# A change to a kernel

A Trainium2 kernel in Tile. Each change is traced through the code before it is run; then its result is given, and at the end why.

## The inputs

From the reference program:

~~~python
D_MODEL = 1024
BATCH = 1
SEQ = 256
DEPTH = 2
N_MIXERS = 2
N_A_LAYERS = (DEPTH + N_MIXERS - 1) // N_MIXERS
N_B_LAYERS = DEPTH // N_MIXERS
HG_HEADS = 8
HG_DK = D_MODEL // HG_HEADS
HG_DV = D_MODEL // HG_HEADS
HG_CHUNK = 128
LRU_WIDTH = D_MODEL
LRU_BLOCKS = 4
LRU_BW = LRU_WIDTH // LRU_BLOCKS
CONV_W = 4
CONV_LEFT = 2
LRU_C = 8.0
PEER_HEADS = 8
PEER_NKEYS = 128
PEER_NEXPERTS = PEER_NKEYS * PEER_NKEYS
PEER_DQ = 256
PEER_TOPK = 16
PEER_BLOCK = 128
EPS = 1e-6
kernel_name = "hybrid_hgrn2_rglru_peer_encoder"
_drawn_inputs = setup_inputs
def setup_inputs(seed: int = 0) -> dict:
    key = jax.random.key(seed)
    ks = iter(jax.random.split(key, 32))
    D = D_MODEL
    def nrm(shape, scale):
        return jax.random.normal(next(ks), shape, jnp.float32) * scale
    x = nrm((BATCH, SEQ, D), 1.0)
    c = nrm((BATCH, D), 1.0)
    w_ada = nrm((DEPTH, D, 6 * D), 0.5 * D ** -0.5)
    b_ada = nrm((DEPTH, 6 * D), 0.02)
    norm_g = 1.0 + nrm((DEPTH, 2, D), 0.02)
    hg_w_in = nrm((N_A_LAYERS, D, 5 * D), D ** -0.5)
    hg_lb = nrm((N_A_LAYERS, D), 1.0)
    hg_norm_g = 1.0 + nrm((N_A_LAYERS, D), 0.02)
    hg_w_out = nrm((N_A_LAYERS, D, D), D ** -0.5)
    lru_w_in = nrm((N_B_LAYERS, D, 2 * LRU_WIDTH), D ** -0.5)
    lru_conv_w = nrm((N_B_LAYERS, CONV_W, LRU_WIDTH), 0.5)
    lru_conv_b = nrm((N_B_LAYERS, LRU_WIDTH), 0.02)
    lru_w_a = nrm((N_B_LAYERS, 2, LRU_BLOCKS, LRU_BW, LRU_BW), LRU_BW ** -0.5)
    lru_b_a = nrm((N_B_LAYERS, 2, LRU_WIDTH), 0.02)
    lru_w_x = nrm((N_B_LAYERS, 2, LRU_BLOCKS, LRU_BW, LRU_BW), LRU_BW ** -0.5)
    lru_b_x = nrm((N_B_LAYERS, 2, LRU_WIDTH), 0.02)
    a_c = jax.random.uniform(next(ks), (N_B_LAYERS, 2, LRU_WIDTH), jnp.float32, 0.9, 0.999)
    a_base = a_c ** (1.0 / LRU_C)
    lru_lam = jnp.log(a_base) - jnp.log1p(-a_base)
    lru_w_out = nrm((N_B_LAYERS, LRU_WIDTH, D), LRU_WIDTH ** -0.5)
    peer_w_q = nrm((DEPTH, D, PEER_HEADS * PEER_DQ), D ** -0.5)
    peer_keys = nrm((DEPTH, PEER_HEADS, 2, PEER_NKEYS, PEER_DQ // 2), (PEER_DQ // 2) ** -0.5)
    peer_u = nrm((DEPTH, PEER_NEXPERTS, D), D ** -0.5)
    peer_v = nrm((DEPTH, PEER_NEXPERTS, D), PEER_HEADS ** -0.5)
    final_g = 1.0 + nrm((D,), 0.02)
    return {"x": x, "c": c, "w_ada": w_ada, "b_ada": b_ada, "norm_g": norm_g,
            "hg_w_in": hg_w_in, "hg_lb": hg_lb, "hg_norm_g": hg_norm_g, "hg_w_out": hg_w_out,
            "lru_w_in": lru_w_in, "lru_conv_w": lru_conv_w, "lru_conv_b": lru_conv_b,
            "lru_w_a": lru_w_a, "lru_b_a": lru_b_a, "lru_w_x": lru_w_x, "lru_b_x": lru_b_x,
            "lru_lam": lru_lam, "lru_w_out": lru_w_out,
            "peer_w_q": peer_w_q, "peer_keys": peer_keys, "peer_u": peer_u, "peer_v": peer_v,
            "final_g": final_g}
def setup_inputs(seed=0):
    import zlib
    import numpy as np
    out = dict(_drawn_inputs(seed))
    spreads = {}
    factors = {'norm_g': 3.158,
     'hg_norm_g': 8.0,
     'lru_b_a': 49.589,
     'lru_b_x': 32.997,
     'final_g': 7.848,
     'lru_conv_b': 3.549}
    for name, (base, spread) in spreads.items():
        noise = np.random.default_rng([zlib.crc32(name.encode()), seed]).standard_normal(out[name].shape)
        drawn = base * np.exp(spread * noise) if base else spread * noise
        out[name] = __import__('jax').numpy.asarray(drawn.astype(out[name].dtype))
    for name, factor in factors.items():
        out[name] = (out[name] * factor).astype(out[name].dtype)
    return out
~~~

## The kernel

This version passes the check below. Parts that the changes do not touch are left out, as marked.

~~~python
from contextlib import ExitStack
import numpy as np
import concourse.bacc as bacc
import concourse.bass as bass
import concourse.tile as tile
from concourse import mybir
from concourse._compat import with_exitstack
from concourse.bass_utils import run_bass_kernel_spmd
F32 = mybir.dt.float32
F32R = mybir.dt.float32r
F16 = mybir.dt.float16
U32 = mybir.dt.uint32
I32 = mybir.dt.int32
AF = mybir.ActivationFunctionType
OP = mybir.AluOpType
AX = mybir.AxisListType
P = 128
D = 1024
S = 256
# ... lines 20 to 26 stand in the diff
NEG = -3.0e38
TREE = 2.6
FULL = {1, 2}
ADAS = '100301002000001'
# ... lines 31 to 49 stand in the diff
for _n, _w in (("c", 8), ("b_ada", 96), ("norm_g", 32), ("hg_lb", 8), ("hg_norm_g", 8),
               ("conv_w", 32), ("conv_b", 8), ("b_a", 16), ("b_x", 16), ("lam", 16)):
    SM[_n] = (_o, _o + _w)
    _o += _w
# ... lines 54 to 60 stand in the diff
STARTS = [16, 24, 29, 33, 36, 38, 40, 42, 43, 44, 45, 46, 47, 48, 49]
def rows(n):
    return 16 // (n + 1)
@with_exitstack
def body(ctx, tc, A, out):
    nc = tc.nc
    pool = ctx.enter_context(tc.tile_pool(name="sb", bufs=1))
    psp = ctx.enter_context(tc.tile_pool(name="ps", bufs=1, space=bass.MemoryType.PSUM))
    ctx.enter_context(tc.manual_schedule())
# ... lines 70 to 76 stand in the diff
    co = pool.tile([P, NCONST], F32, name="consts")
    mod = pool.tile([P, 2, 48], F32, name="mod")
    PS = psp.tile([P, 8, 512], F32, name="psum")
    def sv(n):
        a, b = SM[n]
        return sm[:, a:b]
    def cv(n):
        a, b = CO[n]
        return co[:, a:b]
    ident = cv("ident")
    iota = cv("iota")
    def at(v):
# ... lines 89 to 95 stand in the diff
    nc.sync.dma_start(XT, A["xt"].rearrange("p (k t) -> p k t", k=KD))
    nc.sync.dma_start(sm, A["smalls"])
    order = []
    def peer_v(i, g):
        return A["peer_v"][i, g]
    ada = [[("ada", i, s) for s in range(24)] for i in range(2)]
    order += [it for k in range(KD) for it in (("mix", k), ("hg_k", k))]
    def weave(xs, ys, start, every, many=1):
        zs, ys = [], list(ys)
        for n, x_ in enumerate(xs):
            zs.append(x_)
            for _ in range(many):
                if n >= start and (n - start) % every == 0 and ys:
                    zs.append(ys.pop(0))
        assert not ys
        return zs
    order += [("hg_s", 0)] + ada[0][8:8 + ADA_OPEN]
    rest0 = ada[0][8 + ADA_OPEN:20]
    for n, it in enumerate([("hg_s", s) for s in range(1, 4)] + [("hg_v", s) for s in range(4)] +
                           [("hg_s", 4 + s) for s in range(4)] + [("hg_o", s) for s in range(4)]):
        order.append(it)
# ... lines 117 to 150 stand in the diff
            return peer_v(it[1], it[2])
        if k == "ada":
            return A["w_ada"][it[1], it[2]]
        if k == "wq":
# ... lines 155 to 174 stand in the diff
    def take(kind):
        n = st["taken"]
        assert order[n][0] == kind, (order[n], kind)
        assert n < st["issued"], (n, order[n])
        st["taken"] += 1
        return n, AR[:, at(held[n])]
    def free(n):
        del held[n]
        pump()
    def reserve(*slabs):
        for z in slabs:
            if z in allowed:
                allowed.remove(z)
    def release(*slabs):
        for z in slabs:
            assert z not in allowed
            allowed.append(z)
        pump()
    def idle(*slabs):
        for z in slabs:
            assert z not in held.values() and z not in allowed, (z, held, st)
    queue = []
    sides = []
    wsn = [0]
    credit = [0.0]
    def side(budget):
        credit[0] += budget
        while sides and credit[0] > 0:
            try:
                cost = next(sides[0])
            except StopIteration:
                sides.pop(0)
                continue
            credit[0] -= cost
        if not sides:
            credit[0] = 0.0
    def drain_sides():
        while sides:
            side(1e9)
    def settle(gen):
        while gen in sides:
            side(1.0)
# ... lines 217 to 252 left out
    def lin_full(kind, o_of, post, cost, hf):
        n, raw = take(kind)
        for half in range(2):
# ... lines 256 to 262 left out
    def lin_slab(kind, o_of, post, cost=0.0, hf=None):
        n, raw = take(kind)
        rh = lambda k: H[:, 0, k, :]
        rl = lambda k: H[:, 1, k, :]
        for half in range(2):
            box = {}
            def prep(half=half, box=box):
                hi, lo = split(raw[:, half * 1024:(half + 1) * 1024])
                box["w"] = (lambda k: hi[:, k * P:(k + 1) * P], lambda k: lo[:, k * P:(k + 1) * P])
                if half == 1:
                    free(n)
            def mm(half=half, box=box):
                mm3(o_of(half), box["w"], (rh, rl), KD)
            push(prep, mm, (lambda half=half: post(half)), cost)
    def lin_pair(kind, bank, post):
        n, raw = take(kind)
        ws = []
        def prep():
            for half in range(2):
                ws.append(split(raw[:, half * 1024:(half + 1) * 1024]))
            free(n)
        def mm():
            for r, a in ((0, 0), (0, 1), (1, 0)):
                for k in range(KD):
                    for half in range(2):
                        PE.matmul(PS[:, bank, half * S:half * S + S], ws[half][a][:, k * P:(k + 1) * P], H[:, r, k],
# ... lines 289 to 299 stand in the diff
            PE.matmul(PS[:, bank + k // 4, k % 4 * P:(k % 4 + 1) * P], ones, diag[:, k % 2], start=True, stop=True)
            if k % 2:
                yield 0.8
    cs = pool.tile([P, KD], F32, name="cond")
    def cond_copy(bank):
        ACT.activation(cb.rearrange("p (a d) -> p a d", a=2), PS[:, bank:bank + 2], AF.Copy)
    def load_cond(bank):
        yield from row_bcast(cs, bank)
        cond_copy(bank)
    def ada_slab():
        n, raw = take("ada")
        i, s = order[n][1:]
        for m in range(2):
            col = 2 * s + m
            r_ = raw[:, m * 1024:(m + 1) * 1024]
            V.scalar_tensor_tensor(r_, r_, 1.0, cb, op0=OP.mult, op1=OP.mult, accum_out=mod[:, i, col:col + 1])
        free(n)
        if s % 4 == 3:
            c0 = 2 * (s - 3)
            V.tensor_tensor(mod[:, i, c0:c0 + 8], mod[:, i, c0:c0 + 8],
                            sv("b_ada")[:, i * 48 + c0:i * 48 + c0 + 8], op=OP.add)
            if c0 == 40:
                V.tensor_scalar(mod[:, i, c0:c0 + 8], mod[:, i, c0:c0 + 8], 1.0 / GS16, None, op0=OP.mult)
    def weaved():
        while st["taken"] < len(order) and order[st["taken"]][0] == "ada":
            ada_slab()
# ... lines 326 to 332 stand in the diff
        ACT.activation(dst[:parts], PS[:parts, bank, :S], AF.Sqrt, bias=epst[:parts, 0:1])
        V.reciprocal(dst[:parts], dst[:parts])
    def square_acc(k, sq, bank):
        q3 = slab(sq).rearrange("p (k t) -> p k t", k=KD)
        ACT.activation(q3[:, k], XT[:, k], AF.Square)
        PE.matmul(PS[:, bank, :S], ones, q3[:, k], start=k == 0, stop=k == KD - 1)
    def norm_h(i, which, s_h, bank):
# ... lines 340 to 342 left out
        h3 = slab(s_h).rearrange("p (k t) -> p k t", k=KD)
        V.scalar_tensor_tensor(gsc, sc, 1.0, sv("norm_g")[:, g0:g0 + 8], op0=OP.add, op1=OP.mult)
        rsqrt_mean(bank, rinv)
        for k in range(KD):
            V.scalar_tensor_tensor(h3[:, k], XT[:, k], gsc[:, k:k + 1], rinv, op0=OP.mult, op1=OP.mult)
            ACT.activation(H[:, 0, k], h3[:, k], AF.Identity, bias=sh[:, k:k + 1])
        for k in range(KD):
            V.scalar_tensor_tensor(H[:, 1, k], h3[:, k], sh[:, k:k + 1], H[:, 0, k], op0=OP.add, op1=OP.subtract)
# ... lines 351 to 365 left out
    def out_proj(kind, h_of, half0, gate, sq):
        def wout(s, cost):
            n, raw = take(kind)
# ... lines 369 to 393 left out
    def softplus():
        spt = SC[:, 0:128].rearrange("p (a b) -> p a b", a=8)
        u, z, z2, w, sp, t0 = (spt[:, n] for n in range(6))
        lam = sv("lam")
        ACT.activation(u, lam, AF.Abs)
        ACT.activation(u, u, AF.Exp, scale=-1.0)
        yield 1.0
        V.tensor_scalar(t0, u, 2.0, None, op0=OP.add)
        V.reciprocal(t0, t0)
        V.tensor_tensor(z, u, t0, op=OP.mult)
        V.tensor_tensor(z2, z, z, op=OP.mult)
        V.memset(w, 1.0 / 21.0)
        for n in range(9, -1, -1):
            V.tensor_tensor(w, w, z2, op=OP.mult)
            yield 0.2
            V.tensor_scalar(w, w, 1.0 / (2 * n + 1), None, op0=OP.add)
            yield 0.2
        V.tensor_tensor(w, w, z, op=OP.mult)
        V.tensor_scalar(t0, lam, -1.0, 0.0, op0=OP.mult, op1=OP.max)
        V.scalar_tensor_tensor(sp, w, 2.0, t0, op0=OP.mult, op1=OP.add)
        V.tensor_scalar(m8, sp, -LRU_C, None, op0=OP.mult)
        yield 0.2
    def hgrn2():
        MSK, QS, HF, VS, GS, ATS = 0, 1, 2, 3, 4, 5
        grp = [(7, 8, 9), (10, 11, 12)]
        msk = slab(MSK)[:, :7 * P].bitcast(I32).rearrange("p (l t) -> p l t", l=7)
        bh = slab(MSK)[:8, 7 * P:15 * P].rearrange("p (h t) -> p h t", h=8)
        eh = cv("eh").rearrange("p (h m) -> p h m", h=8)
# ... lines 422 to 431 left out
        hf = slab(HF).rearrange("p (h t) -> p h t", h=8)
        def opening():
            ng = sv("norm_g")
            def modulation(k):
                n, raw = take("mix")
# ... lines 437 to 449 left out
            w_ = 1024
            while w_ >= S:
                V.tensor_tensor(q2[:, 0:w_], q2[:, 0:w_], q2[:, w_:2 * w_], op=OP.add)
                w_ //= 2
            PE.matmul(PS[:, 7, :S], ones, q2[:, 0:S], start=True, stop=True)
            sqrt_table()
            ACT.activation(rinv, PS[:, 7, :S], AF.Sqrt, bias=epst[:, 0:1])
# ... lines 457 to 459 left out
            V.tensor_scalar(gsc, sv("b_ada")[:, 8:16], 1.0, None, op0=OP.add)
            V.reciprocal(rinv, rinv)
            for k in range(KD):
                sh, sc = mod[:, 0, k:k + 1], mod[:, 0, 8 + k:9 + k]
                V.tensor_scalar(sc, sc, gsc[:, k:k + 1], ng[:, k:k + 1], op0=OP.add, op1=OP.mult)
                V.tensor_tensor(sh, sh, sv("b_ada")[:, k:k + 1], op=OP.add)
                V.scalar_tensor_tensor(hf[:, k], XT[:, k], sc, rinv, op0=OP.mult, op1=OP.mult)
                ACT.activation(hf[:, k], hf[:, k], AF.Identity, bias=sh)
                ACT.activation(H[:, 0, k], hf[:, k], AF.Copy)
# ... lines 469 to 475 stand in the diff
                next(nxt, None)
                V.tensor_tensor(H[:, 1, k], hf[:, k], H[:, 0, k], op=OP.subtract)
                if k not in RAWK:
                    ws.append(split(raw[:, 1024:2048]))
                for _ in nxt:
                    pass
                sets = ((0, 0), (0, 1), (1, 0))
                for half in (1, 0):
                    steps = [(r_, a, z) for r_, a in sets for z in range(8)]
                    if half and k in RAWK:
                        for z in range(8):
                            PE.matmul(PS[:, 4 + z // 2, z % 2 * S:z % 2 * S + S],
                                      raw[:, (8 + z) * P:(9 + z) * P], hf[:, k],
                                      start=k == 0 and z % 2 == 0, stop=k == KD - 1, skip_group_check=True)
                        continue
                    if k == KD - 1:
                        steps = [(r_, a, z) for y in range(0, 8, 2) for r_, a in sets for z in (y, y + 1)]
                    for r_, a, z in steps:
                        PE.matmul(PS[:, 4 * half + z // 2, z % 2 * S:z % 2 * S + S],
                                  ws[half][a][:, z * P:(z + 1) * P], H[:, r_, k],
# ... lines 496 to 508 left out
        def proj_post(part, g, s, b, bare=False):
# ... lines 510 to 519 left out
            for z in range(2):
                ACT.activation(PP[:, l0 + z, d], PP[:, l0 + z, d], AF.Identity,
                               scale=oml[:, h0 + z:h0 + z + 1], bias=lb[:, h0 + z:h0 + z + 1])
# ... lines 523 to 541 left out
        def tree(g):
            QQ, KK, PP = views(g)
            h0 = 4 * g
            tb = [0]
# ... lines 546 to 606 left out
        for part, g, s, b in ((1, 0, 0, 4), (0, 0, 0, 0), (0, 0, 1, 1), (1, 0, 1, 5),
                              (2, 0, 0, 6), (2, 0, 1, 7), (0, 1, 0, 2), (0, 1, 1, 3)):
# ... lines 609 to 616 left out
        for part, s in ((1, 1), (2, 0), (2, 1)):
# ... lines 618 to 620 left out
        def heads(g):
            for pr in (2 * g, 2 * g + 1):
# ... lines 623 to 628 left out
                pv = PS[:, b].rearrange("p (m t) -> p m t", m=2)
# ... lines 630 to 646 left out
        def gated(g):
            dst = H2 if g == 0 else H[:, :, 4:8]
# ... lines 649 to 657 left out
        for s in range(4):
            n, raw = take("hg_v")
# ... lines 660 to 665 left out
            def mm(half, b=b, box=box):
                hi, lo = box[half]
                for tb in range(2):
                    o = PS[:, b, tb * S:(tb + 1) * S]
                    ts = slice(tb * P, (tb + 1) * P)
                    for z in range(4):
                        k = half * 4 + z
                        zs = slice(z * S, (z + 1) * S)
# ... lines 674 to 676 left out
                    for z in range(4):
                        k = half * 4 + z
                        zs = slice(z * S, (z + 1) * S)
# ... lines 680 to 710 left out
        def last():
            drain_sides()
# ... lines 713 to 721 left out
    def rglru():
# ... lines 723 to 731 left out
        def win(s, cost=0.0):
            b = 6 + s % 2
            def post(half):
                if half == 0:
                    return
                pv = PS[:, b].rearrange("p (m t) -> p m t", m=2)
# ... lines 738 to 756 left out
        def gate(n, cost=0.0):
            ni, raw = take("gate")
            for which in range(2):
# ... lines 760 to 769 left out
                def post(which=which, b0=b0):
                    bias = sv("b_x") if which else sv("b_a")
                    dst = gi[n] if which else tt[n]
                    for o in range(2):
                        for d in range(2):
                            c = 8 * d + 2 * n + o
                            ACT.activation(dst[:, o, d], PS[:, b0 + o, d * S:(d + 1) * S], AF.Sigmoid,
                                           bias=bias[:, c:c + 1])
                            if which == 0:
                                V.tensor_scalar(tt[n][:, o, d], tt[n][:, o, d], m8[:, c:c + 1], None, op0=OP.mult)
                    if which:
# ... lines 781 to 783 left out
                        if n % 2:
                            sides.append(recur((n - 1, n)))
                push(None, mm, post, cost)
        rev = lambda x, d: x[:, slice(None) if d == 0 else slice(None, None, -1)]
        def recur(ns):
# ... lines 789 to 794 left out
            for n in ns:
                V.scalar_tensor_tensor(ig[n], al[n], 1.0, ig[n], op0=OP.add, op1=OP.mult)
                yield 1.2
                V.tensor_tensor(gi[n], gi[n], ig[n], op=OP.mult)
                yield 1.2
                for k in range(2):
                    for d in range(2):
                        V.tensor_tensor_scan(rev(ig[n][:, k, d], d), rev(al[n][:, k, d], d), rev(gi[n][:, k, d], d),
                                             0.0, op0=OP.mult, op1=OP.add)
# ... lines 804 to 810 stand in the diff
                ACT.activation(halves[kh][:, 0, 2 * n - 4 * kh:2 * n - 4 * kh + 2], tt[n][:, :, 0], AF.Copy)
                yield 0.6
            for n in (2 * kh, 2 * kh + 1):
                ks = slice(2 * n - 4 * kh, 2 * n - 4 * kh + 2)
                V.tensor_tensor(halves[kh][:, 1, ks], tt[n][:, :, 0], halves[kh][:, 0, ks], op=OP.subtract)
# ... lines 816 to 831 left out
        wout = out_proj("lru_o", lambda kh: halves[kh], low, mod[:, 1, 16:24], 8)
        for s in range(2):
            wout(s, C_LRU)
        def last():
            drain_sides()
            yield
        first(lambda: wout(2, 0), last())
        weaved()
        wout(3, 0)
        weaved()
# ... lines 842 to 854 stand in the diff
        idle(8, 9, 10, 11, 12)
        qT = slabs(8, 2).rearrange("p a (m t) -> p (a m) t", m=8)
        keys = slab(10).rearrange("p (m t) -> p m t", m=16)
        nc.sync.dma_start(keys, A["keys"][i].rearrange("p (m t) -> p m t", m=16))
# ... lines 859 to 870 left out
        ri1, ri2, rj = (W12[:, 1024 + n * P:1024 + (n + 1) * P].rearrange("p (m z) -> p m z", m=8) for n in range(3))
# ... lines 872 to 874 left out
        def wq(s):
            b = s % 2
            def post(half):
                if half == 1:
                    ACT.activation(qT[:, 2 * s:2 * s + 2], PS[:, b].rearrange("p (m t) -> p m t", m=2), AF.Copy)
            if s == 0:
                lin_pair("wq", b, post)
# ... lines 882 to 887 stand in the diff
            wq(s)
            weaved()
        def top16(val, idx, xs, ws):
            n = range(len(xs))
            for m in n:
                V.max(val[m][:, 0:8], xs[m])
            for m in n:
                V.max_index(idx[m][:, 0:8], val[m][:, 0:8], xs[m])
            yield
            for m in n:
                V.match_replace(ws[m], val[m][:, 0:8], xs[m], NEG)
# ... lines 899 to 904 left out
        def routing():
            for tb in range(2):
# ... lines 907 to 913 left out
                ts = tsb[:, tb * 8:tb * 8 + 8]
# ... lines 915 to 922 left out
                for r in range(5):
                    w_ = rows(r)
# ... lines 925 to 934 left out
                for h in range(0, 8, 4):
                    for _ in top16([ts[:, h + m] for m in range(4)], [pu[:, h + m] for m in range(4)],
# ... lines 937 to 939 left out
                V.tensor_tensor(df, f4[:, :, 0, 1:16], f4[:, :, 0, 0:15], op=OP.subtract)
                for z in range(4):
                    hs = slice(2 * z, 2 * z + 2)
                    flat = lambda a: a[:, hs].rearrange("p m z -> p (m z)")
                    over = lambda a, n: a[:, None, :].to_broadcast([P, 32, n])
# ... lines 945 to 947 left out
                    V.tensor_tensor(g3, flat(pf)[:, :, None].to_broadcast([P, 32, 15]), over(cv("thr"), 15), op=OP.is_ge)
                    V.tensor_tensor(wb, g3, over(cv("dst"), 15), op=OP.mult)
                    yield 1.2
                    V.tensor_reduce(flat(rj), wb, axis=AX.X, op=OP.add)
                    V.tensor_tensor(flat(rj), flat(pf), flat(rj), op=OP.subtract)
                    V.tensor_tensor(g4, g4, df[:, hs, None, :].to_broadcast([P, 2, 16, 15]), op=OP.mult)
                    yield 1.2
                    V.tensor_reduce(flat(ri1), g3, axis=AX.X, op=OP.add)
# ... lines 956 to 962 stand in the diff
                    yield 1.2
                yield 3.0
                tt = slice(tb * P, (tb + 1) * P)
                for n, (r_, t_) in enumerate(((ri1, T1), (ri2, T2))):
                    PE.transpose(PS[:, 2, n * P:(n + 1) * P], r_.rearrange("p m z -> p (m z)"), ident)
                yield 3.0
                for n, t_ in enumerate((T1, T2)):
                    ACT.activation(t_[:, tt], PS[:, 2, n * P:(n + 1) * P], AF.Copy, scale=-1.0)
                yield 0.2
            ge = rr.rearrange("p a (m z) -> p (a m) z", z=16)
            V.tensor_tensor(ge, tsb, tsb[:, :, 0:1].to_broadcast([P, 16, 16]), op=OP.subtract)
# ... lines 974 to 976 left out
            V.tensor_reduce(rs, ge, axis=AX.X, op=OP.add)
            V.reciprocal(rs, rs)
            V.tensor_tensor(ge, ge, rs[:, :, None].to_broadcast([P, 16, 16]), op=OP.mult)
            yield 3.0
            for tb in range(2):
                PE.transpose(PS[:, 3, tb * P:(tb + 1) * P], rr[:, tb], ident)
            yield 3.0
            g_ = PS[:, 3, 0:S]
            rf = tsb.rearrange("p m z -> p (m z)")
            ACT.activation(TG[:, 0], g_, AF.Copy, scale=GS16)
            V.scalar_tensor_tensor(TG[:, 1], g_, GS16, TG[:, 0], op0=OP.mult, op1=OP.subtract)
# ... lines 988 to 994 stand in the diff
        s1n = [0]
        def s1(cost):
            n = st["taken"]
            g = order[n][2]
            b = s1n[0] % 2
            s1n[0] += 1
# ... lines 1001 to 1052 stand in the diff
            g = order[n][2]
            if g == 63 and i == 1:
                boxes = []
# ... lines 1056 to 1062 stand in the diff
                    free(n)
                def mm():
                    for tb in range(2):
                        for dh in range(2):
                            for z, (w_, r_) in enumerate(boxes):
                                for a, v_ in ((0, 0), (1, 0), (0, 1)):
                                    PE.matmul(PS[:, 4 + 2 * tb + dh], w_[:, a, tb * P:(tb + 1) * P],
                                              r_[v_][:, dh * 512:(dh + 1) * 512], start=False,
                                              stop=(z, a, v_) == (1, 0, 1), skip_group_check=True)
                push(prep, mm, None, cost)
                return
            for half in range(2):
                j = 2 * g + half
                box = {}
                def prep(half=half, j=j, box=box):
                    hi, lo = split(raw[:, half * 1024:(half + 1) * 1024])
                    if half == 1:
                        free(n)
                    z = wtn[0] % 4
# ... lines 1082 to 1143 stand in the diff
        for dh in range(2):
            for tb in range(2):
                eng = ACT.copy if tb else V.tensor_copy
                eng(osb[:, tb, dh * 512:(dh + 1) * 512], PS[:, 4 + 2 * tb + dh])
        for k in range(KD):
            for tb in range(2):
                PE.transpose(PS[:, k, tb * P:tb * P + P], osb[:, tb, k * P:(k + 1) * P], ident)
        for k in range(KD):
# ... lines 1152 to 1155 left out
    def pre_final():
        xr = slab(XR).rearrange("p (c d) -> p c d", c=2)
        fg, g2 = slab(FG)[:, 0:D], slab(G2)[:, 0:D]
        nc.sync.dma_start(fg, bass.AP(tensor=A["final_g"].tensor, offset=A["final_g"].offset, ap=[[0, P], [1, D]]))
        for k in range(KD):
            b = k % 2
            for tb in range(2):
                PE.transpose(PS[:, b, tb * P:(tb + 1) * P], XT[:, k, tb * P:(tb + 1) * P], ident)
# ... lines 1164 to 1168 left out
    def final():
        xr = slab(XR).rearrange("p (c d) -> p c d", c=2)
        fg, g2 = slab(FG)[:, 0:D], slab(G2)[:, 0:D]
# ... lines 1172 to 1174 left out
        def add(tb, dh):
            ds = slice(dh * 512, (dh + 1) * 512)
            V.tensor_tensor(y[:, tb, ds], PS[:, 4 + 2 * tb + dh], g2[:, ds], op=OP.mult)
            V.tensor_tensor(xr[:, tb, ds], xr[:, tb, ds], y[:, tb, ds], op=OP.add)
            z = 4 * tb + dh
            ACT.activation(y[:, tb, ds], xr[:, tb, ds], AF.Square, accum_out=ss[:, z:z + 1])
# ... lines 1181 to 1184 left out
        def scale(tb):
# ... lines 1186 to 1209 left out
def layout(x, c, w_ada, b_ada, norm_g, hg_w_in, hg_lb, hg_norm_g, hg_w_out, lru_w_in, lru_conv_w, lru_conv_b,
           lru_w_a, lru_b_a, lru_w_x, lru_b_x, lru_lam, lru_w_out, peer_w_q, peer_keys, peer_u, peer_v, final_g):
    arr = lambda a: np.ascontiguousarray(np.asarray(a))
    def cols(a):
        a = np.asarray(a)
        return a.reshape(-1, P).T
    def stat(w):
        w = np.asarray(w)
        m = w.shape[1] // 256
        return arr(w.reshape(KD, P, m, 2, P).transpose(2, 1, 3, 0, 4)).reshape(m, P, SL)
    def mov(w):
        w = np.asarray(w)
        m = w.shape[1] // 256
        return arr(w.reshape(KD, P, m, 256).transpose(2, 1, 0, 3)).reshape(m, P, SL)
    def outp(w):
        return arr(w.reshape(2, 4, P, 2, 4, P).transpose(0, 3, 2, 4, 1, 5)).reshape(4, P, SL)
    gate = np.stack([np.asarray(lru_w_a)[0], np.asarray(lru_w_x)[0]]).reshape(2, 2, 4, 2, P, 2, P)
    gate = arr(gate.transpose(2, 4, 0, 1, 5, 3, 6)).reshape(4, P, SL)
    small = {"c": c, "b_ada": b_ada, "norm_g": norm_g, "hg_lb": hg_lb, "hg_norm_g": hg_norm_g, "conv_w": lru_conv_w,
             "conv_b": lru_conv_b, "b_a": lru_b_a, "b_x": lru_b_x, "lam": lru_lam}
    hw = np.asarray(hg_w_in)[0]
    s_, t_ = np.arange(P)[:, None], np.arange(P)[None, :]
    masks = np.stack([((s_ ^ t_) >> l) == 1 for l in range(7)], 1).astype(np.int32).reshape(P, 7 * P)
    consts = np.zeros((P, NCONST), np.float32)
# ... lines 1234 to 1240 stand in the diff
    bh = np.repeat(np.eye(8, dtype=np.float32), P, axis=1)
# ... lines 1242 to 1248 stand in the diff
        "mix": arr(np.asarray(w_ada)[0][:, :2 * D].T.reshape(2, KD, P, D).transpose(1, 2, 0, 3)).reshape(KD, P, SL),
        "hg_k": arr(np.concatenate([hw[:, :D], hw[:, D:D + 512], hw[:, 2 * D:2 * D + 512]], axis=1)).reshape(KD, P, SL),
        "hg_s": stat(np.concatenate([hw[:, D + 512:2 * D], hw[:, 2 * D + 512:3 * D], hw[:, 4 * D:]], axis=1)),
        "hg_v": mov(hw[:, 3 * D:4 * D]),
        "hg_o": outp(np.asarray(hg_w_out)[0]),
        "lru_in": stat(np.asarray(lru_w_in)[0]),
        "gate": gate,
        "lru_o": outp(np.asarray(lru_w_out)[0]),
        "w_q": np.stack([stat(w) for w in np.asarray(peer_w_q)]),
        "keys": arr(np.asarray(peer_keys).reshape(2, 16, P, P).transpose(0, 3, 1, 2)).reshape(2, P, SL),
        "peer_u": arr(pu).reshape(2, 64, P, SL),
        "peer_v": arr(np.asarray(peer_v).reshape(2, P, 64, SL).transpose(0, 2, 1, 3)),
        "final_g": arr(final_g), "c": arr(c).reshape(D),
# ... lines 1262 to 1268 stand in the diff
    with tile.TileContext(nc) as tc:
        body(tc, aps, out)
    r = run_bass_kernel_spmd(nc, [{f"{k}_dram": v for k, v in arrs.items()}], core_ids=[0])
    return np.asarray(r.results[0]["out_0_dram"]).reshape(1, S, D)
~~~

## The check

Each version is built for the chip and then run in the instruction-level simulator with its race detector on. The run must end, and the outputs must be finite and agree with the reference within bounds. A version can fail by a data race, a semaphore race, a deadlock, NaN or inf, wrong values, a read of memory that it has not written, or a refusal by the build. The simulator fills memory that was never written with NaN and refuses most reads of bytes that still belong to an earlier tile. Tile gives a tile its slot at its first write; tiles of one tag take their slots in the order in which the code first writes them, while other ready work may be reordered; a deadlock over slots is found when the kernel is built.

## Change 1, to the kernel above

~~~diff
--- before.py
+++ after.py
@@ -20,7 +20,7 @@
 KD = 8
 SL = 2048
 NSL = 14
-NRAW = 3
+NRAW = 5
 NWS = 3
 EPS = 1e-6
 LRU_C = 8.0
@@ -31,19 +31,16 @@
 RAWK = {0, 1, 2, 3, 4, 5, 6, 7}
 TREEF = 3.5
 C_LRU = 1.6
-ACT1 = 2
-ACTN = 4
 HEADS0 = 1
 GATED0 = 1
 C_ACT = 1.5
 ADA_OPEN = 4
-NADA_R = 7
-ADA_R0 = 1
-ADA_T0 = 24
-ADA_TE = 1
+ADA_T0 = 13
+ADA_TE = 2
+GLEAD = 2
 GS16 = 32768.0
-C_ROUTE = 1.55
-C_G0 = 1.7
+C_ROUTE = 1.8
+C_G0 = 2.0
 C_G1 = 1.45
 SM = {}
 _o = 0
@@ -54,7 +51,7 @@
 NSMALL = _o
 CO = {}
 _o = 0
-for _n, _w in (("ident", 128), ("iota", 128), ("thr", 15), ("dst", 15), ("eh", 64)):
+for _n, _w in (("ident", 128), ("iota", 16), ("thr", 15), ("dst", 15), ("eh", 64)):
     CO[_n] = (_o, _o + _w)
     _o += _w
 NCONST = _o
@@ -70,7 +67,9 @@
     V, ACT, PE = nc.vector, nc.scalar, nc.tensor
     AR = pool.tile([P, NSL + NRAW, SL], F32, name="arena")
     H = pool.tile([P, 2, KD, S], F32R, name="hsplit")
-    H2 = pool.tile([P, 2, 4, S], F32R, name="gsplit")
+    def half_h():
+        return pool.tile([P, 2, 4, S], F32R, name="gsplit", tag="gsplit")
+    H2 = half_h()
     WS = pool.tile([P, NWS, 2, 1024], F32R, name="wsplit")
     XT = pool.tile([P, KD, S], F32, name="xT")
     sm = pool.tile([P, NSMALL], F32, name="smalls")
@@ -89,7 +88,7 @@
         return (v + NSL - 8) % NSL if v < NSL else v
     def slabs(v, n):
         a = at(v)
-        assert a + n <= NSL
+        assert a + n <= (NSL if v < NSL else NSL + NRAW)
         return AR[:, a:a + n]
     def slab(v):
         return AR[:, at(v)]
@@ -117,34 +116,35 @@
         for _ in range(int(ADAS[n])):
             order.append(rest0.pop(0))
     assert not rest0
-    NP1 = NSL - 8
-    def peer_plan(i):
-        s1a = [("u", i, g) for g in range(32)]
-        s1b = [("u", i, g) for g in range(32, 32 + NP1 * 4)]
-        rest = []
-        g1, g2 = 32 + NP1 * 4, 0
-        while g1 < 64:
-            rest += [("v", i, g2 + z) for z in range(4)]
-            rest += [("u", i, g1 + z) for z in range(4)]
-            g1 += 4
-            g2 += 4
-        tail = [("v", i, g) for g in range(g2, 64)]
-        return s1a, s1b, rest, tail
-    plans = [peer_plan(0), peer_plan(1)]
-    later = ada[0][20:] + ada[1]
-    p0 = plans[0]
-    NR, NL = NADA_R, 24
-    plans[0] = (p0[0], p0[1], weave(p0[2], later[:NR], ADA_R0, 2), weave(p0[3], later[NR:NL], len(p0[3]) - ADA_T0, ADA_TE))
+    def with_gates(i, xs):
+        zs = []
+        for it in xs:
+            if it[0] == "v":
+                for q in range(8):
+                    if max(0, 8 * q - GLEAD) == it[2]:
+                        zs += [("gd", i, 2 * q), ("gd", i, 2 * q + 1)]
+            zs.append(it)
+        return zs
+    us = [[("u", i, g) for g in range(64)] for i in range(2)]
+    vs = [[("v", i, g) for g in range(64)] for i in range(2)]
+    vs[0] = weave(vs[0], ada[0][20:] + ada[1][:20], ADA_T0, ADA_TE)
+    vs = [with_gates(i, vs[i]) for i in range(2)]
     for i in range(2):
         if i == 1:
             order += [("lru_in", 0), ("lru_in", 1), ("gate", 0), ("lru_in", 2), ("gate", 1), ("lru_in", 3)]
             order += [("gate", 2), ("gate", 3)] + [("lru_in", s) for s in range(4, 8)]
             order += [("lru_o", s) for s in range(4)]
         order += weave([("wq", i, s) for s in range(8)], ada[1][20:] if i else [], 1, 1)
-        s1a, s1b, rest, tail = plans[i]
-        order += s1a + s1b + rest + tail
+        order += us[i] + vs[i]
+    Gd = [nc.dram_tensor(f"gates{i}", (P, 32 * P * 8), F32, kind="Internal").ap().rearrange(
+        "p (g j t) -> p g j t", g=32, t=8) for i in range(2)]
+    Xd = [nc.dram_tensor(f"resid{i}", (P, KD * S), F32, kind="Internal").ap().rearrange("p (k t) -> p k t", k=KD)
+          for i in range(2)]
     def src(it):
         k = it[0]
+        if k == "gd":
+            q, th = it[2] // 2, it[2] % 2
+            return Gd[it[1]][:, th * 16:(th + 1) * 16, q * 16:(q + 1) * 16, :].rearrange("p g j t -> p g (j t)")
         if k == "u":
             return A["peer_u"][it[1], it[2]]
         if k == "v":
@@ -155,20 +155,25 @@
             return A["w_q"][it[1], it[2]]
         return A[k][it[1]]
     st = {"issued": 0, "taken": 0}
-    allowed = [3, 4, 10, 11, 12, 13, 14, 15, 16]
+    allowed = [3, 4, 10, 11, 12, 13, 14, 15, 16, 17, 18]
     held = {}
+    tabled = set()
     def pump():
         while st["issued"] < len(order):
             z = next((a for a in allowed if a not in held.values()), None)
             if z is None:
                 return
             n = st["issued"]
+            if order[n][0] == "gd" and order[n][1] not in tabled:
+                return
             allowed.remove(z)
             allowed.append(z)
             held[n] = z
             if n == 0:
                 for m in range(2):
                     nc.sync.dma_start(AR[:, at(z), m * 1024:(m + 1) * 1024], src(order[n])[:, m * 1024:(m + 1) * 1024])
+            elif order[n][0] == "gd":
+                nc.sync.dma_start(AR[:, at(z)].rearrange("p (g x) -> p g x", g=16), src(order[n]))
             else:
                 nc.sync.dma_start(AR[:, at(z)], src(order[n]))
             st["issued"] += 1
@@ -289,11 +294,11 @@
                                   start=(r, a, k, half) == (0, 0, 0, 0), stop=(r, k) == (1, KD - 1),
                                   skip_group_check=True)
         push(prep, mm, lambda: post(1))
-    SC = pool.tile([P, 2560], F32, name="scratch")
+    SC = pool.tile([P, 2368], F32, name="scratch")
     cb = SC[:, 1024:2048]
     ones = pool.tile([P, P], F32, name="ones")
     V.memset(ones, 1.0 / D)
-    diag = SC[:, 2048:2304].rearrange("p (n z) -> p n z", n=2)
+    diag = SC[:, 256:512].rearrange("p (n z) -> p n z", n=2)
     def row_bcast(cols, bank):
         for k in range(KD):
             V.tensor_scalar(diag[:, k % 2], ident, cols[:, k:k + 1], float(D), op0=OP.mult, op1=OP.mult)
@@ -326,7 +331,7 @@
     epst = pool.tile([P, 2], F32, name="eps")
     V.memset(epst, EPS)
     gsc = SC[:, 2080:2088]
-    rinv = SC[:, 2304:2560]
+    rinv = SC[:, 2112:2368]
     def sqrt_table():
         ACT.activation(epst[:, 1:2], epst[:, 0:1], AF.Sqrt)
     def rsqrt_mean(bank, dst, parts=P):
@@ -469,7 +474,7 @@
                 if k == 1:
                     bounds()
                 if k == 2:
-                    V.tensor_scalar(io2, iota[:, :, None].to_broadcast([P, P, 2]), -1.0, None, op0=OP.mult)
+                    nc.sync.dma_start(io2, A["iota2"].rearrange("p (j z) -> p j z", z=2))
                 n, raw = take("hg_k")
                 nxt = modulation(k + 1) if k < KD - 1 else iter(())
                 ws = [split(raw[:, 0:1024])]
@@ -804,7 +809,7 @@
                 yield 1.4
                 V.tensor_tensor(tt[n][:, :, 0], ig[n][:, :, 0], ig[n][:, :, 1], op=OP.add)
                 yield 0.6
-        halves = (H2, H[:, :, 4:8])
+        halves = (half_h(), H[:, :, 4:8])
         def gated(kh):
             for n in (2 * kh, 2 * kh + 1):
                 V.tensor_tensor(tt[n][:, :, 0], tt[n][:, :, 0], yg[:, 2 * n:2 * n + 2], op=OP.mult)
@@ -842,13 +847,12 @@
     T1 = pool.tile([P, S], F16, name="T1")
     T2 = pool.tile([P, S], F16, name="T2")
     TG = pool.tile([P, 2, S], F16, name="TG")
-    WT = H2.rearrange("p a (z b) t -> p (a z) b t", b=2)
     NTB = 8
     io2 = pool.tile([P, P, 2], F16, name="iota2")
     SCB = SC.bitcast(F16)
     P1 = SCB[:, 0:2048].rearrange("p (b i t) -> p b i t", b=2, t=NTB)
-    P2 = SCB[:, 2048:4096].rearrange("p (b g j t) -> p b g j t", b=2, g=2, t=NTB)
-    EQ = SCB[:, 4096:4608].rearrange("p (j t) -> p j t", t=NTB)
+    EQ = SCB[:, 2048:3072].rearrange("p (j t) -> p j t", t=NTB)
+    STG = XT.rearrange("p k t -> p (k t)").rearrange("p (b j t) -> p b j t", b=2, t=NTB)
     def peer(i):
         idle(0)
         release(*[z for z in range(3, 7) if z not in allowed])
@@ -882,6 +886,7 @@
             else:
                 lin_slab("wq", lambda half: PS[:, b, half * S:half * S + S], post)
         first(lambda: wq(0), norm_h(i, 1, 0, 2))
+        nc.sync.dma_start(Xd[i], XT)
         release(*[z for z in (2, 7) if z not in allowed])
         reserve(*range(8), 13)
         for s in range(1, 8):
@@ -956,7 +961,7 @@
                     V.tensor_tensor(ri1[:, hs], ri1[:, hs], f4[:, hs, 0, 0:1].to_broadcast([P, 2, 16]), op=OP.add)
                     e3 = big[:, 512:1024].rearrange("p (s z) -> p s z", z=16)
                     e4 = big[:, 512:1024].rearrange("p (m s z) -> p m s z", m=2, z=16)
-                    V.tensor_tensor(e3, flat(rj)[:, :, None].to_broadcast([P, 32, 16]), over(iota[:, 0:16], 16), op=OP.is_equal)
+                    V.tensor_tensor(e3, flat(rj)[:, :, None].to_broadcast([P, 32, 16]), over(iota, 16), op=OP.is_equal)
                     yield 1.3
                     V.tensor_tensor(e4, e4, f4[:, hs, 1, None, :].to_broadcast([P, 2, 16, 16]), op=OP.mult)
                     V.tensor_reduce(flat(ri2), e3, axis=AX.X, op=OP.add)
@@ -988,7 +993,7 @@
             yield 1.2
         def aslab(j):
             s = j // 8
-            return s if s < NSL else s - NSL
+            return s if s < NSL else s + 3
         def acol(j, n=1):
             s = aslab(j)
             return AR[:, at(s), (j % 8) * S:(j % 8 + n) * S]
@@ -1001,52 +1006,59 @@
             def post(half):
                 if half == 1:
                     ACT.activation(acol(2 * g, 2), PS[:, b], AF.Gelu_apprx_tanh)
-                    if g == 31:
-                        sides.append(gmats(0))
-                    elif g == last_u:
-                        sides.append(gmats(1))
             lin_slab("u", lambda half: PS[:, b, half * S:half * S + S], post, cost)
-        def gmats(hf):
-            on_act = range(ACT1, S // NTB - 1, ACTN) if hf else ()
-            def ahead(n, part):
-                if n in on_act:
-                    for t in range(4 * part, 4 * part + 4):
-                        ACT.activation(P1[:, n % 2, :, t], iota, AF.Abs, bias=T1[:, n * NTB + t:n * NTB + t + 1])
+        def gmats():
+            P2 = pool.tile([P, 2, 2, P, NTB], F16, name="gsplit", tag="gsplit")
             def build(n):
                 bf = n % 2
                 ts = slice(n * NTB, (n + 1) * NTB)
-                for dst, t_, j0, w_ in ((EQ, T2, hf * 64, 64), (P1[:, bf], T1, 0, P)):
-                    if w_ == P and n in on_act:
-                        continue
+                for dst, t_ in ((EQ, T2), (P1[:, bf], T1)):
                     V.tensor_tensor(dst.rearrange("p j (u v) -> p j u v", v=2),
-                                    io2[:, j0:j0 + w_, None, :].to_broadcast([P, w_, NTB // 2, 2]),
+                                    io2[:, :, None, :].to_broadcast([P, P, NTB // 2, 2]),
                                     t_[:, None, ts].rearrange("p o (u v) -> p o u v", v=2).to_broadcast(
-                                        [P, w_, NTB // 2, 2]), op=OP.is_equal)
-                V.tensor_tensor(P2[:, bf], EQ[:, None].to_broadcast([P, 2, 64, NTB]),
-                                TG[:, :, None, ts].to_broadcast([P, 2, 64, NTB]), op=OP.mult)
-            def mult(t0, bf):
-                b = 2 + (t0 // 8) % 2
-                for t in range(NTB):
-                    for g in range(2):
-                        PE.matmul(PS[:, b, t * 64:(t + 1) * 64], P1[:, bf, :, t], P2[:, bf, g, :, t],
-                                  start=g == 0, stop=g == 1)
-                if t0 % 8 == 8 - NTB:
-                    tq = t0 - t0 % 8
-                    pv = PS[:, b].rearrange("p (t j) -> p t j", j=64)
-                    av = slabs(aslab(hf * 64), 8).rearrange("p a (j t) -> p t (a j)", t=S)[:, tq:tq + 8, :]
-                    V.tensor_tensor(av, av, pv, op=OP.mult)
+                                        [P, P, NTB // 2, 2]), op=OP.is_equal)
+                V.tensor_tensor(P2[:, bf], EQ[:, None].to_broadcast([P, 2, P, NTB]),
+                                TG[:, :, None, ts].to_broadcast([P, 2, P, NTB]), op=OP.mult)
+            def mult(m):
+                b = 2 + 2 * (m % 3)
+                n, h = m // 2, m % 2
+                for t in range(4):
+                    PE.matmul(PS[:, b + t // 2, t % 2 * S:(t % 2 + 1) * S], P1[:, n % 2, :, 4 * h + t],
+                              P2[:, n % 2, :, :, 4 * h + t], start=True, stop=True)
+            def evict(m):
+                b = 2 + 2 * (m % 3)
+                pv = PS[:, b:b + 2].rearrange("p a (t g j) -> p g j (a t)", t=2, g=2)
+                st_ = STG[:, m // 2 % 2, :, m % 2 * 4:m % 2 * 4 + 4]
+                ACT.activation(st_, pv[:, 0], AF.Copy)
+                V.tensor_tensor(st_, pv[:, 1], st_, op=OP.add)
+                if m % 2:
+                    nc.scalar.dma_start(Gd[i][:, m // 2].rearrange("p j t -> p (j t)"),
+                                        STG[:, m // 2 % 2].rearrange("p j t -> p (j t)"))
             for n in range(S // NTB):
-                if n - 1 in on_act:
-                    ACT.activation(P1[:, (n - 1) % 2], P1[:, (n - 1) % 2], AF.Relu, scale=-1.0, bias=1.0)
-                ahead(n, 0)
                 build(n)
-                yield 1.0 if n in on_act else 1.6
-                ahead(n, 1)
+                yield 2.7
                 if n:
-                    mult((n - 1) * NTB, (n - 1) % 2)
-                    yield 0.6
-            mult(S - NTB, (S // NTB - 1) % 2)
-            yield 0.3
+                    evict(2 * n - 2)
+                    yield 0.7
+                mult(2 * n)
+                if n:
+                    evict(2 * n - 1)
+                    yield 0.7
+                mult(2 * n + 1)
+            yield 1.0
+            for m in (S // 4 - 2, S // 4 - 1):
+                evict(m)
+                yield 0.7
+            tabled.add(i)
+            pump()
+        def gates():
+            n, raw = take("gd")
+            q, th = order[n][2] // 2, order[n][2] % 2
+            av = slabs(aslab(16 * q), 2).rearrange("p a (j t) -> p (a j) t", t=S)[:, :, th * P:(th + 1) * P].rearrange(
+                "p j (g t) -> p j g t", t=8)
+            V.tensor_tensor(av, av, raw.rearrange("p (g j t) -> p j g t", g=16, t=8), op=OP.mult)
+            free(n)
+        box_wt = []
         wtn = [0]
         def s2(cost):
             n, raw = take("v")
@@ -1056,7 +1068,7 @@
                 def prep():
                     for half in range(2):
                         hi, lo = split(raw[:, half * 1024:(half + 1) * 1024])
-                        w_ = WT[:, (wtn[0] + half) % 4]
+                        w_ = box_wt[0][:, (wtn[0] + half) % 4]
                         ACT.activation(w_[:, 0], acol(126 + half), AF.Copy)
                         V.tensor_tensor(w_[:, 1], acol(126 + half), w_[:, 0], op=OP.subtract)
                         boxes.append((w_, (hi, lo)))
@@ -1082,62 +1094,62 @@
                     wtn[0] += 1
                     box["v"] = (hi, lo)
                     box["z"] = z
-                    ACT.activation(WT[:, z, 0], acol(j), AF.Copy)
-                    V.tensor_tensor(WT[:, z, 1], acol(j), WT[:, z, 0], op=OP.subtract)
+                    ACT.activation(box_wt[0][:, z, 0], acol(j), AF.Copy)
+                    V.tensor_tensor(box_wt[0][:, z, 1], acol(j), box_wt[0][:, z, 0], op=OP.subtract)
                 def mm(j=j, box=box):
                     hi, lo = box["v"]
                     z = box["z"]
                     sets = ((0, hi), (1, hi), (0, lo))
                     steps = [(a, r, tb, dh) for a, r in sets for tb in range(2) for dh in range(2)]
                     for a, r, tb, dh in steps:
-                                PE.matmul(PS[:, 4 + 2 * tb + dh], WT[:, z, a, tb * P:(tb + 1) * P],
+                                PE.matmul(PS[:, 4 + 2 * tb + dh], box_wt[0][:, z, a, tb * P:(tb + 1) * P],
                                           r[:, dh * 512:(dh + 1) * 512], start=(j == 0 and a == 0 and r is hi),
                                           stop=False, skip_group_check=True)
                 push(prep, mm, None, cost)
-        s1a, s1b, rest, tail = plans[i]
-        last_u = [it[2] for it in rest if it[0] == "u"][-1]
         sides.append(routing())
-        for n, it in enumerate(s1a):
-            if n % 4 == 0:
+        sides.append(gmats())
+        for n in range(64):
+            if n < 32 and n % 4 == 0:
                 idle(n // 4)
-            s1(C_ROUTE)
-        idle(8, 9, 10, 11, 12, 13)
-        for n, it in enumerate(s1b):
-            if n == 12:
-                while len(sides) > 1:
-                    side(1.0)
-            s1(C_G0)
+            elif n == 32:
+                idle(8, 9, 10, 11, 12, 13)
+            elif n == 44:
+                reserve(17, 18)
+            elif n == 56:
+                idle(17, 18)
+            s1(C_ROUTE if n < 32 else C_G0)
         drain_sides()
+        box_wt.append(half_h().rearrange("p a (z b) t -> p (a z) b t", b=2))
         cond = load_cond(2)
         if i == 0:
             sides.append(cond)
-        for it in rest:
-            if it[0] == "ada":
-                settle(cond)
-                weaved()
-            else:
-                s1(0.4) if it[0] == "u" else s2(0.4)
-        for it in tail:
+            sides.append(softplus())
+        for it in vs[i]:
             if it[0] == "ada":
                 settle(cond)
                 weaved()
                 continue
-            if it[2] == 32:
-                drain_sides()
-                if i == 0:
-                    cond = load_cond(2)
-                    sides.append(cond)
-                    sides.append(softplus())
-                    release(3, 4, 5, 6, 7)
+            if it[0] == "gd":
+                gates()
+                continue
+            g = it[2]
+            if g == 4:
+                nc.sync.dma_start(XT, Xd[i])
+            elif g == 18:
+                release(0, 1, 2)
+            elif g == 34 and i == 0:
+                release(3, 4, 5, 6, 7)
+            elif g == 52 and i == 0:
+                reserve(0, 1, 2, 3, 4, 5, 6)
+            elif g == 58 and i == 0:
+                release(13)
             s2(C_G1)
-            if it[2] == 63 and i == 1:
+            if g == 63 and i == 1:
                 flush()
-            if i == 1 and it[2] == 44:
+            if i == 1 and g == 44:
                 sides.append(pre_final())
-            if i == 0 and it[2] == 52:
-                reserve(3, 4, 5, 6)
-            if i == 0 and it[2] == 57:
-                release(13)
+        if i == 0:
+            release(17, 18)
     def finish():
         osb = slab(0).rearrange("p (c d) -> p c d", c=2)
         sqrt_table()
@@ -1234,7 +1246,7 @@
     def setc(n, v):
         consts[:, CO[n][0]:CO[n][1]] = v
     setc("ident", np.eye(P, dtype=np.float32))
-    setc("iota", np.arange(P, dtype=np.float32)[None, :])
+    setc("iota", np.arange(16, dtype=np.float32)[None, :])
     setc("thr", np.array(STARTS, np.float32)[None, :])
     setc("dst", np.diff(np.array([0] + STARTS)).astype(np.float32)[None, :])
     setc("eh", (np.eye(8, dtype=np.float32) / P).reshape(1, 64))
@@ -1242,7 +1254,7 @@
     pu = np.asarray(peer_u).reshape(2, P, 64, 2, KD, P).transpose(0, 2, 5, 3, 4, 1)
     return {
         "smalls": arr(np.concatenate([cols(small[n]) for n in SM], axis=1)),
-        "consts": consts, "masks": masks, "bh": bh,
+        "consts": consts, "iota2": np.broadcast_to(-np.repeat(np.arange(P), 2).astype(np.float16), (P, 2 * P)).copy(), "masks": masks, "bh": bh,
         "xt": arr(np.asarray(x)[0].T.reshape(KD, P, S).transpose(1, 0, 2)).reshape(P, SL),
         "w_ada": arr(np.asarray(w_ada).transpose(0, 2, 1).reshape(2, 24, 2, P, D).transpose(0, 1, 3, 2, 4)).reshape(
             2, 24, P, SL),
@@ -1262,7 +1274,7 @@
     }
 def kernel(**inputs):
     arrs = layout(**inputs)
-    nc = bacc.Bacc("TRN2", target_bir_lowering=False, num_devices=1)
+    nc = bacc.Bacc("TRN2", target_bir_lowering=False, num_devices=1, dynamic_dma_scratch_size=1024)
     aps = {k: nc.dram_tensor(f"{k}_dram", v.shape, mybir.dt.from_np(v.dtype), kind="ExternalInput").ap()
            for k, v in arrs.items()}
     out = nc.dram_tensor("out_0_dram", (S, D), F32, kind="ExternalOutput").ap()
~~~

### Trace

1. Hunks in order.
- Constants: NRAW 5; ADA_* replaced; GLEAD added; "iota" cut to 16 columns.
- `half_h()` makes tiles of tag "gsplit". `slabs` may reach 19.
- Order: all u, then all v with "gd" items and ada woven in. Internal DRAM `Gd`, `Xd`.
- `allowed` gains 17, 18. `tabled` holds back gd loads.
- SC is 2368 wide; diag moves to 256:512, rinv to 2112:2368. io2 is loaded by DMA.
- rglru takes its own half tile. EQ moves in SC, STG is laid over XT, P2 takes the tag.
- XT is saved after norm_h. `aslab` maps 14, 15 to 17, 18.
- gmats is rewritten over banks 2-7, with `gates`, `box_wt` and a new schedule. Layout gains iota2. DMA scratch is set to 1024.

2. Does SBUF fit? Arena 19*8192 = 155648; H 16384; gsplit 8192 (the F32R tile is 2*4*256*4, P2 is 2*2*128*8*2, both 8192); WS 24576; XT 8192. These make 212992. Small tiles: sm 240*4 = 960, consts 238*4 = 952, mod 384, SC 9472, ones 512, cond 32, eps 8, T1 and T2 1024, TG 1024, io2 512: 14880. The total is 227872, about 227904 with 32-byte padding. The Trainium skill's SBUF page gives 224 KiB active, 229376; less 1024 of scratch leaves about 228,200, so about 300 spare. The old version summed the same way to about 212736 under about 212,800, so small tiles in left-out lines take at most about 100. It fits. The scratch serves the Pool queue's descriptors; every printed DMA is on sync or scalar.

3. Is the shared tag safe with one slot? First writes come in the order H2 (hgrn2), P2 (peer 0), box_wt half, rglru half, P2 (peer 1), box_wt half. Does an older tile get read after the next one's first write? hgrn2's matmuls precede eight wq and many u slabs before build(0). P2's last read is mult(63), emitted before `drain_sides()` returns; `box_wt.append(half_h()...)` follows. rglru calls half_h early, but the first write is in `gated`, after lru_in and gate slabs push out the last s2 matmuls. lru_o is followed by all of wq before P2 again. No cycle in the printed code.

4. PSUM rotation, b = 2+2*(m%3). n=0: mult 0 (banks 2,3), mult 1 (4,5). n=1: evict 0, mult 2 (6,7), evict 1, mult 3 (2,3), whose pair was evicted. n=31: evict 60, mult 62, evict 61, mult 63; the tail evicts 62 and 63. Each matmul has `start=True, stop=True` on 256 columns. Two share a bank, but the second start clears bits and not data, and nothing accumulates. s1 uses banks 0,1; routing uses 2-7 and precedes gmats in `sides`; s2's banks 4-7 start after the drain. P1's half n%2 is rebuilt at n+2, after mult(2n+1).

5. Evict shapes: pv has strides j=1 and (a t)=256, four tokens, since a*512+t*256 merges. ACT copies the hi part; V adds the lo part from PSUM to SBUF st_, so V has only one PSUM input. Token 4h+t sits at bank t//2, half t%2, matching the (a t) order. STG is 2*128*8 = 2048 floats, exactly XT.

6. XT is overwritten by STG: is it saved and returned? `nc.sync.dma_start(Xd[i], XT)` follows norm_h. The first evict is a write after that DMA's read of the XT tile, so it waits for the save to complete. At g=4 `nc.sync.dma_start(XT, Xd[i])` writes the tile after the last STG store read it. The save is therefore complete before the reload even without tracking on Xd. No printed line wants the residual between; pre_final (g=44) and finish come later.

7. Gd has no such tile chain: stores are on the scalar queue, loads on sync. The DMA page says neither queue nor engine orders a read behind an earlier write; only a completion semaphore does. `tabled.add(i)` followed by `pump()` puts every load after all 32 stores in program order, so the ordering needs a tracked dependency on the DRAM tensor. Tile generates semaphores from read-after-write access history; no printed line excludes an Internal DRAM tensor, and none proves it is included. This remains the main open risk.

8. Gate indices. src for (q, th) gives 16 g of 16 j by 8 t, 2048 floats; `gates` reads (g j t) into p j g t against av [16 j, 16 g, 8 t]. q=0: slabs 0,1 sit at arena 6,7. q=3: slabs 6,7 at 12,13, within 14. q=6: 12,13 at 4,5. q=7: aslab(112)=17, slabs 17,18, 17+2 = 19, allowed. gd for q stands before v max(0, 8q-2): q=1 before v6 while v8 first reads j=16. The last u posts concern slabs 17,18 and are emitted long before q=7 at v54.

9. Slab bookkeeping. After the reserve, allowed is 14-18. At n=44 slabs 17,18 leave; at most five u are in flight, so they are free by n=56, where acol(112) is first written. At gd the pump stops; after tabled it has all three slots, so gd0, gd1 and v0 are issued, and the two `free` calls in `gates` issue v1 and v2. `take`'s assert holds. release(0,1,2) at g=18: j<24 means g<12, done. release(3..7) at g=34: g<32, done. At g=52 up to eleven slots are prefetched, while eighteen items remain before lru_in, so held slabs 0-6 drain before finish writes slab 0. Slab 13 covers g 52-55 and is released at 58.

10. `release(17, 18)` follows s2(63) of layer 0 directly. Could a load land on acol(127) before prep reads it? push is left out. The old code released 3..7 just after s2(31), whose prep reads slab 7, so the same zero margin worked there: evidence that prep is emitted inside push.

11. In layer 1, slabs 0-2 now carry v raws to the end while pre_final writes XR, FG and G2. Their numbers are left out. Old acol 112-127 lived in slabs 0 and 1 until the end, so those three were not at 0 or 1; slab 2 cannot be ruled out.

12. SC overlaps: P1 0:1024, EQ 1024:1536, cb 1024:2048. Layer 1's last ada (after wq 4) uses cb before gmats; layer 0 reloads cond after the drain. cond runs before softplus in `sides`; diag 256:512 and softplus 0:128 are disjoint, as is rinv. What else hgrn2 keeps at 256:512 is left out.

13. Remaining. The ada weave needs 24 places; n=13,15,...,59 gives them before v63. io2 holds -j in fp16, matching T1's `scale=-1.0`, and its DMA precedes its first read by far. `over(iota, 16)` is [P,32,16]. Routing gets 32*1.8 = 57.6 before n=32 against 49.6 earlier, so it ends before slabs 8-13 are overwritten.

14. Weighing: no certain fault was met. Possible ones are an untracked Gd dependency (a race), then XR, FG or G2 on slab 2 (wrong values). The riskiest new access is the gd load of Gd; `if order[n][0] == "gd" and order[n][1] not in tabled` places it after every store, leaving the semaphore to Tile. The forecast is a pass.

Verdict before the run: it passes the check (chance of passing: 74 in 100).

### Result

The version passed the check.

## Why change 1 passed

A near version produced NaN or inf:

~~~text
NonfiniteError: gates0 has 32768 nan elements, 12.5%
~~~

From that version to this one:

~~~diff
--- before.py
+++ after.py
@@ -158,4 +158,5 @@
     allowed = [3, 4, 10, 11, 12, 13, 14, 15, 16, 17, 18]
     held = {}
+    tabled = set()
     def pump():
         while st["issued"] < len(order):
@@ -164,4 +165,6 @@
                 return
             n = st["issued"]
+            if order[n][0] == "gd" and order[n][1] not in tabled:
+                return
             allowed.remove(z)
             allowed.append(z)
@@ -1047,4 +1050,6 @@
                 evict(m)
                 yield 0.7
+            tabled.add(i)
+            pump()
         def gates():
             n, raw = take("gd")
~~~

The easiest place to break is the DRAM round trip through `Gd`. `pump()` runs from every `free`, ahead of use, and in `us[i] + vs[i]` the first "gd" item stands right behind the last u. Program order decides which data a load sees, so a load emitted before `gmats` has emitted its stores reads bytes nobody has written.

The line that keeps it right is `if order[n][0] == "gd" and order[n][1] not in tabled`, with `tabled.add(i)` and `pump()` placed after the last `evict`. All 32 stores then precede every load in program order, and `drain_sides()` finishes the generator before the first `gates()`.

The near version lacks exactly these lines, and its message fits. One gd load moves 128*2048 = 262144 elements, and 32768 is 12.5% of that. It equals 128*2*16*8, two of the load's sixteen g blocks. Likely the second load (g 16 to 31) was emitted when thirty blocks had been stored. The rule is from the code; the NaN filling is from the check's description. The DMA page says one queue or engine does not order a read behind an earlier write, so a completion wait is also needed; the passing run, with its race detector, reported no missing one.

On a chip. No chip run of this version is shown, and a pass in the simulator leaves that open.

The trace in hindsight. The forecast was right. Step 7 decided it: it named the `Gd` loads as the main risk and `tabled` as the line that places them behind "all 32 stores", which is the line the near version lacks. Recounted: step 13's routing budget does not hold as counted. `lin_slab` calls `push` with `cost` once for each half, so twice a slab, and the yields printed in `routing` alone add up to 58.8, more than its 57.6; that number could not show that routing ends before n=32. The result settles, for the simulator, step 7's doubt whether the dependency through `Gd` is tracked, step 10's `release(17, 18)` and step 11's possible clash on slab 2. Steps 10, 11 and 12 rested on left-out lines (`push`, the numbers of XR, FG and G2, and hgrn2's use of SC); step 2 bounded the left-out tiles at about 100 bytes only from the old version's fit. The trace named no certain fault.

To carry over. When a change sends data through DRAM and a prefetcher issues the loads ahead of use, check that the prefetcher cannot emit a load before the code that emits the matching stores has run.
